# A change to a kernel

A Trainium2 kernel in raw Bass. Each change is traced through the code before it is run; then its result is given, and at the end why.

## The inputs

From the reference program:

~~~python
D_MODEL = 2048
BATCH = 1
SEQ = 256
DEPTH = 1
PLE_DIM = 256
A_HEADS = 16
A_KV_GROUPS = 4
A_REP = A_HEADS // A_KV_GROUPS
HEAD_DIM = 64
A_WIDTH = A_HEADS * HEAD_DIM
A_KV_WIDTH = A_KV_GROUPS * HEAD_DIM
CMP_LEN = 32
CMP_STRIDE = 16
CMP_RATIO = CMP_LEN // CMP_STRIDE
SEL_BLOCK = 64
SEL_TOP_N = 16
WINDOW = 512
Q_BLOCK = 128
FORCE_BONUS = 1000.0
B_WIDTH = D_MODEL // 2
B_GROUPS = 8
B_GROUP_DIM = B_WIDTH // B_GROUPS
B_CHUNK = 128
N_BRANCHES = 2
NEG = -1e30
EPS = 1e-6
IN_SPLITS = [A_WIDTH,
             6 * A_KV_WIDTH,
             3 * A_HEADS,
             A_WIDTH,
             2 * B_WIDTH,
             B_WIDTH,
             N_BRANCHES * D_MODEL]
IN_WIDTH = int(sum(IN_SPLITS))
SPLIT_IDX = [int(c) for c in np.cumsum(IN_SPLITS)[:-1]]
POOL_WIDTH = D_MODEL // 2
POOL_WINDOWS = (2, 4, 8, 16)
POOL_GROUP = POOL_WIDTH // len(POOL_WINDOWS)
LRU_WIDTH = D_MODEL // 2
LRU_HEADS = 8
LRU_HEAD_DIM = LRU_WIDTH // LRU_HEADS
CONV_WIDTH = 4
LRU_C = 8.0
def setup_inputs(seed=0):
    out = dict(first_inputs(seed))
    for name, value in second_inputs(seed + 1).items():
        if name != "x":
            out[name + "_2"] = value
    return out
def setup_inputs(seed=0):
    import zlib
    import numpy as np
    out = dict(_drawn_inputs(seed))
    spreads = {}
    factors = {'cmp_pe_k': 8.0,
     'cmp_w1_k': 2.703,
     'cmp_w2_k': 2.749,
     'cmp_pe_v': 3.517,
     'ln_v_g': 4.116,
     'ln_v_b': 25.263,
     'sgu_b': 3.284,
     'norm1_g_2': 2.744,
     'pool_b_2': 13.698,
     'pool_scale_2': 9.995,
     'gate_a_b_2': 64.0,
     'gate_x_b_2': 53.425,
     'norm_f_g_2': 21.89,
     'conv_b_2': 6.515,
     'norm2_g_2': 24.775}
    for name, (base, spread) in spreads.items():
        noise = np.random.default_rng([zlib.crc32(name.encode()), seed]).standard_normal(out[name].shape)
        drawn = base * np.exp(spread * noise) if base else spread * noise
        out[name] = __import__('jax').numpy.asarray(drawn.astype(out[name].dtype))
    for name, factor in factors.items():
        out[name] = (out[name] * factor).astype(out[name].dtype)
    return out
~~~

## The kernel

This version passes the check below. Parts that the changes do not touch are left out, as marked.

~~~python
from contextlib import ExitStack
import numpy as np
import concourse.bass as bass
from concourse import mybir
P = 128
TOK = 256
HALVES = TOK // P
D = 2048
KT = D // P
HEADS, GROUPS, HD = 16, 4, 64
REP = HEADS // GROUPS
A_WIDTH = HEADS * HD
# ... lines 13 to 23 left out
PEER_HEADS, KEYS, TOPK = 8, 128, 16
# ... lines 25 to 40 left out
QUARTERS = 4
# ... lines 42 to 46 left out
def section_starts():
    start, at = 0, {}
    for name, (panels, _) in SECTIONS.items():
        at[name] = start
# ... lines 51 to 66 left out
    at, col = {}, 0
    for name, rows in VEC_A + VEC_B:
        at[name] = (col, rows)
        col += rows
    return at, col
VEC_AT, VEC_COLS = vec_columns()
VEC_B_ROWS = VEC_COLS - P
ONCE = (
    "x_in", "vec_in", "sgu_in", "cmp_in", "pnat_in", "xnat_in", "wple_in", "blk2_in", "keys_in", "bc2_in", "bcf_in",
    "out_done",
    "ident_ready", "ones_ready", "dist_ready", "half_ready", "zero_ready", "pad_zeroed", "wt_ready",
    "vec_t", "vecs_ready", "xss_ready", "xrt_ready", "xn_ready", "xt_done",
    "xh_ready", "x_ready", "sum_ready", "ss_done", "rt_ready",
    "kv_evac", "gl_ready", "gl_t", "gates_ready", "vt_done", "vall_ready", "dup_done", "kpad_a", "kpad_v",
    "kab_ready", "hid_done", "hid_tanh", "hid_turned", "hid_ready", "kc_done", "kc_ready", "kcdup_done", "kcpad_ready",
    "mean_done", "xc_ready", "vsq_ready", "var_done", "vrt_ready", "y_ready", "yt_done", "vn_ready", "sv_done",
    "sgu_t", "sgu_t_evac", "ob_ready", "pt_t", "pt_ready", "xt2_done", "xt2_ready",
# ... lines 84 to 90 stand in the diff
    "pt_done", "pts_ready", "pv_done", "o_free", "up_done", "x1_ready", "tg_looped", "pg_done", "x2_ready", "h2_ready", "sq_step",
    "top_ready", "ex_done", "idx_ready", "inner_ready", "gel_done", "w_ready",
    "dve_step", "act_step", "pool_step", "uz_step", "soft_step", "top_step", "gel_step",
)
AHEAD = 4
def build(nc, T, out):
    f32, f32r, u32 = mybir.dt.float32, mybir.dt.float32r, mybir.dt.uint32
    ACT, ALU, AX = mybir.ActivationFunctionType, mybir.AluOpType, mybir.AxisListType
    ctx = ExitStack()
    with ctx:
        def sb(name, shape, dt=f32):
            return ctx.enter_context(nc.sbuf_tensor(name, shape, dt))
        S = {n: ctx.enter_context(nc.semaphore(n)) for n in ONCE + LOOPED}
# ... lines 104 to 108 left out
        v_free = [ctx.enter_context(nc.semaphore(f"v_free{s}")) for s in range(4)]
        diag_ready = [ctx.enter_context(nc.semaphore(f"diag_ready{s}")) for s in range(4)]
        with ExitStack() as dense:
            def split(name, *dims):
                return dense.enter_context(nc.sbuf_tensor(name, [P, *dims], f32r))
# ... lines 114 to 117 left out
        RK = sb("RK", [P, 6144])
        RZ = sb("RZ", [P, 12352])
# ... lines 120 to 128 left out
        xnat0 = view(RZ, 0, HALVES, D)
        xsq = [view(RG, 2048, D), view(RK, 0, D)]
# ... lines 131 to 146 left out
        vn = view(RK, 4096, HALVES, BT, P)
        xnat1 = view(RK, 2048, HALVES, D)
# ... lines 149 to 151 left out
        wple = view(RZ, 8256, 2, D)
        pnat = view(RK, 0, HALVES, PLE)
# ... lines 154 to 169 left out
        keysn = view(RK, 0, 2, PEER_HEADS, P)
        keysT = view(RG, 0, 2, PEER_HEADS, KEYS)
        g2bc = view(RG, 2048, D)
        qp = view(RZ, 8256, KT, TOK)
        znat = view(RZ, 4160, HALVES, D)
        ROWS = HALVES * PEER_HEADS
        scores = view(RK, 0, ROWS, 2, KEYS)
        row = view(RK, 4608, 2, KEYS)
        row2 = view(RK, 4864, 2, KEYS)
        cand = view(RK, 5120, TOPK, TOPK)
        cand2 = view(RK, 5376, TOPK, TOPK)
        diag = view(RK, 5632, 4, P)
# ... lines 182 to 188 stand in the diff
                return vbuf[s], v_landed[s], (ROWS - 1) * 64 + 16 * (n + 1), v_free[s], (ROWS - 1) * 4 + 1 + n
            return ubuf[s], u_landed[s], ROWS * 64 + 16 * (n + 1), u_free[s], ROWS * 4 + 1 + n
        ubuf = [view(RAW, (s + 2) % 4 * D, D) for s in range(4)]
        vbuf = [view(EX, (4 + s) * D, D) for s in range(4)]
        stage = view(RZ, 0, HALVES, D)
        ident = sb("ident", [P, P])
        identh = sb("identh", [P, P])
# ... lines 196 to 202 left out
        eps = sb("eps", [P, 2])
# ... lines 204 to 226 left out
        iota16 = sb("iota16", [P, TOPK])
        tv = sb("tv", [P, 2, TOPK])
        ti_u = sb("ti_u", [P, 2, TOPK], u32)
        ti_f = sb("ti_f", [P, 2, TOPK])
        top = sb("top", [P, 2, TOPK])
        pos = sb("pos", [P, TOPK], u32)
        posab = sb("posab", [P, 2, TOPK], u32)
        posf = sb("posf", [P, 2, TOPK])
        pick = sb("pick", [P, 2, TOPK])
        expf = sb("expf", [P, TOPK])
        idxu = sb("idxu", [P, 2, TOPK], u32)
        idxv = sb("idxv", [P, 2, TOPK], u32)
        nm = sb("nm", [P, 2])
        eg = sb("eg", [P, 2, TOPK])
        es = sb("es", [P, 2])
        er = sb("er", [P, 2])
        act = sb("act", [P, 2, TOPK])
        asq = sb("asq", [P, TOPK])
        ain = sb("ain", [P, 2, TOPK])
        ath = sb("ath", [P, 2, TOPK])
# ... lines 247 to 252 stand in the diff
        def bank(b, n=1):
            return PS[:, 512 * b:512 * (b + n)]
        def tiles2(b):
            return bank(b).rearrange("p (t n) -> p t n", t=2)
# ... lines 257 to 283 left out
            def do(self, ins):
                self.n += 1
                ins.then_inc(self.sem, 1)
                self.eng.wait_ge(self.sem, self.n)
        def load_vectors(eng, buf, group):
            r = 0
            for name, rows in group:
                src = vec_rows(name)
                if name.startswith("cmp_pe"):
                    for s in range(2):
                        eng.dma_start(buf[r:r + rows, s * HD:(s + 1) * HD], src).then_inc(S["vec_in"], 16)
                else:
                    eng.dma_start(buf[r:r + rows, :], src).then_inc(S["vec_in"], 16)
                r += rows
        @block.sync
        def _(sp):
            def load(section, j, i, first, second):
                n = STARTS[section] + j
                for u, src in enumerate((first, second)):
                    slot = 2 * (n % 2) + u
                    if n >= 2:
                        sp.wait_ge(S["wl_ready"], quarters_before(section, j, i) + (2 * u + 2 - 2 * QUARTERS))
                    sp.dma_start(raw[:, slot], src).then_inc(w_landed[slot], 16)
            def load_rows(section, j, i, w, cols):
                load(section, j, i, w[:, 0:UNIT_KT, cols], w[:, UNIT_KT:KT, cols])
            for h in range(HALVES):
                sp.dma_start(xnat0[:, h, :], x_v[:, h, :]).then_inc(S["x_in"], 16)
# ... lines 311 to 317 left out
            for j in range(8):
                if j == 2:
                    sp.wait_ge(S["o_free"], 2 * GROUPS + 1)
                    sp.dma_start(sgun, T["sgu_w"][0].rearrange("g t s -> t g s")).then_inc(S["sgu_in"], 16)
                    sp.dma_start(sgub.rearrange("p g n -> p (g n)"), T["sgu_b"][0].rearrange("g t -> (g t)").partition_broadcast(P)).then_inc(S["sgu_in"], 16)
                col = COL_MERGE + (8 + j) * PANEL
                load_rows("merge", j, 0, w_in, slice(col, col + PANEL))
            with sp.Fori(0, 4) as i:
# ... lines 326 to 328 left out
            sp.wait_ge(S["sv_done"], 4)
            for h in range(HALVES):
                sp.dma_start(xnat1[:, h, :], x_v[:, h, :]).then_inc(S["xnat_in"], 16)
            sp.wait_ge(S["x_ready"], 4 * STAGES["branches"] + 2)
            sp.dma_start(pnat, T["p"][0][0].rearrange("(h p) d -> p h d", p=P)).then_inc(S["pnat_in"], 16)
            with sp.Fori(0, 4) as i:
                for j in range(2):
                    load_rows("out", j, i, w_out, bass.ds(i * (2 * PANEL) + j * PANEL, PANEL))
            sp.wait_ge(S["x_ready"], 4 * STAGES["merged"] + 4)
            sp.dma_start(wple, w_ple).then_inc(S["wple_in"], 16)
            sp.dma_start(poolw, T["pool_w_2"][0].rearrange("g (k p) n -> p g k n", p=P)).then_inc(S["blk2_in"], 16)
            sp.dma_start(gaw, T["gate_a_w_2"][0].rearrange("h p n -> p h n")).then_inc(S["blk2_in"], 16)
            sp.dma_start(gxw, T["gate_x_w_2"][0].rearrange("h p n -> p h n")).then_inc(S["blk2_in"], 16)
            with sp.Fori(0, 4) as i:
                for j in range(2):
                    load_rows("ple", j, i, w_gate, bass.ds(i * (2 * PANEL) + j * PANEL, PANEL))
            for n, col in enumerate((B_WIDTH, 0, 2 * B_WIDTH)):
                for j in range(4):
                    load_rows("in2", 4 * n + j, 0, w_in2, slice(col + j * PANEL, col + (j + 1) * PANEL))
            with sp.Fori(0, 4) as i:
                for j in range(2):
                    load_rows("out2", j, i, w_out2, bass.ds(i * (2 * PANEL) + j * PANEL, PANEL))
            sp.wait_ge(S["lru_y"], 4)
            sp.wait_ge(S["pool_y"], 4)
            for s, name in enumerate(("peer_keys1_2", "peer_keys2_2")):
                sp.dma_start(keysn[:, s], T[name][0].rearrange("h k d -> k h d")).then_inc(S["keys_in"], 16)
            sp.dma_start(g2bc, T["norm2_g_2"][0].partition_broadcast(P)).then_inc(S["bc2_in"], 16)
            for j in range(8):
                load_rows("wq", j, 0, w_q, slice(j * PANEL, (j + 1) * PANEL))
# ... lines 358 to 367 stand in the diff
            line.do(g.memset(ident[:], 0.0))
            g.affine_select(out=ident[:], in_=ident[:], compare_op=ALU.not_equal, fill=1.0, base=0,
                            pattern=[[-1, P]], channel_multiplier=1).then_inc(S["ident_ready"], 1)
            g.memset(ones[:], 1.0).then_inc(S["ones_ready"], 1)
            g.memset(eps[:, 0:1], EPS).then_inc(S["ones_ready"], 1)
            g.memset(eps[:, 1:2], 4 * EPS).then_inc(S["ones_ready"], 1)
# ... lines 374 to 380 left out
            for s in range(2):
                v = dup[:, s, :].rearrange("p (a n) -> p a n", a=2)
                line.do(g.affine_select(out=v, in_=v, compare_op=ALU.not_equal, fill=1.0, base=-HD * s,
                                        pattern=[[0, 2], [-1, HD]], channel_multiplier=1))
            for s in range(2):
                line.do(g.memset(half[s * HD:(s + 1) * HD, s:s + 1], 1.0))
# ... lines 387 to 389 left out
            for at, reps, n, step, base in parts:
                v = dist[:, at:at + reps * n].rearrange("p (a n) -> p a n", a=reps)
                line.do(g.iota(v, pattern=[[0, reps], [step, n]], base=base, channel_multiplier=-1,
                               allow_small_or_imprecise_dtypes=True))
                line.do(g.affine_select(out=v, in_=v, compare_op=ALU.is_ge, fill=MASKED, base=-base,
                                        pattern=[[0, reps], [-step, n]], channel_multiplier=1))
            line.do(g.memset(cmask[:], 1.0))
            for s, base in enumerate((CMP_LEN - 1, CMP_LEN - 1 - P)):
                v = cmask[:, s * NCP:(s + 1) * NCP]
                line.do(g.affine_select(out=v, in_=v, compare_op=ALU.is_ge, fill=0.0, base=-base,
                                        pattern=[[-CMP_STRIDE, NCP]], channel_multiplier=1))
            for h in range(HEADS):
                line.do(g.memset(slopes[:, h:h + 1], float(np.float32(2.0) ** np.float32(-8.0 * (h + 1) / HEADS))))
            line.do(g.iota(iota16[:], pattern=[[1, TOPK]], base=0, channel_multiplier=0,
                           allow_small_or_imprecise_dtypes=True))
            line.do(g.memset(identh[:], 0.0))
            g.affine_select(out=identh[:], in_=identh[:], compare_op=ALU.not_equal, fill=0.5, base=0,
# ... lines 407 to 422 left out
            def stepper(before, i, per):
                count = [0]
                def step(ins):
                    count[0] += 1
                    ins.then_inc(S["sq_step"], 1)
                    g.wait_ge(S["sq_step"], i * per + (before + count[0]))
# ... lines 429 to 447 left out
            c1, _ = VEC_AT["final_g"]
# ... lines 449 to 475 left out
            for s in range(4):
                g.sem_inc(u_free[s], 1)
                g.sem_inc(v_free[s], 1)
            def gather(table, buf, landed, free, idx, r, par, k):
                s = k % 4
                g.wait_ge(free[s], r * 4 + (k // 4 + 1))
                g.nop(nofuse=True)
                g.indirect_dma_start(buf[s], None, table,
                                     bass.IndirectOffsetOnAxis(ap=idx[:, par, k:k + 1], axis=0)).then_inc(landed[s], 16)
# ... lines 485 to 505 left out
            g.wait_ge(S["idx_ready"], ROWS * 2)
            for k in range(TOPK):
                buf, landed, _, free, at = last_slot(k)
                g.wait_ge(free, at)
                g.nop(nofuse=True)
                g.indirect_dma_start(buf, None, peer_v, bass.IndirectOffsetOnAxis(ap=idxv[:, 1, k:k + 1], axis=0)).then_inc(landed, 16)
        @block.scalar
        def _(a):
            line = Line(a, S["act_step"])
# ... lines 515 to 544 left out
            a.wait_ge(S["x_in"], 16 * HALVES)
            a.activation(xsq[0], xnat0[:, 0, :], ACT.Square, accum_out=ssn[:, 0:1]).then_inc(S["xss_ready"], 1)
            a.wait_ge(S["xss_ready"], HALVES)
            a.wait_ge(S["ones_ready"], 3)
            a.activation(rtn[:], ssn[:], ACT.Sqrt, scale=1.0 / D, bias=eps[:, 0:1]).then_inc(S["xrt_ready"], 1)
            a.wait_ge(S["xrt_ready"], 2)
            a.activation(xnat0[:, 1, :], xnat0[:, 1, :], ACT.Copy, scale=rsn[:, 1:2]).then_inc(S["xn_ready"], 1)
# ... lines 552 to 558 left out
            for j in range(4):
# ... lines 560 to 562 left out
                a.activation(qT[:, 2 * j:2 * j + 2, :], tiles2(b), ACT.Copy, scale=HD ** -0.5).then_inc(bank_free[b], 1)
# ... lines 564 to 569 left out
            for j in range(6):
# ... lines 571 to 576 left out
                if j == 3:
                    for s in range(2):
                        a.wait_ge(S["hid_done"], s + 1)
                        a.activation(hidt[:, s, :], bank(2 + s)[0:SPANS, 0:P], ACT.Tanh, scale=0.5).then_inc(S["hid_tanh"], 1)
            for j in range(2):
                a.wait_ge(S["dup_done"], j + 1)
                for par in range(2):
                    a.activation(kpad[:, par, 0, 2 * j:2 * j + 2, :], tiles2(4 + j), ACT.Copy,
                                 scale=half[:, par:par + 1]).then_inc(S["kpad_a"], 1)
            with a.Fori(0, GROUPS) as i:
                for j in range(6):
# ... lines 588 to 590 left out
                    if j in (1, 5):
                        a.activation(th[:, b, :], bank(b), ACT.Tanh, scale=0.5).then_inc(S["th_ready"], 1)
                    elif j in (0, 2):
                        a.activation(th[:, b, :], bank(b), ACT.Square).then_inc(S["th_ready"], 1)
                        a.wait_ge(S["gin_ready"], i * 2 + (j // 2 + 1))
                        a.activation(th[:, b, :], gin[:], ACT.Tanh, scale=GELU_S * GELU_C).then_inc(S["th_ready"], 1)
# ... lines 597 to 609 left out
                    if j < 4:
                        a.wait_ge(S["t_ready"], i * 4 + (j + 1))
                        segments = ((0, TOK), (TOK, TOK), (512, P), (640, P), (768, NCP), (784, NCP))
                        for n, (at, size) in enumerate(segments):
                            ins = a.activation(eT[:, at:at + size], sT[:, at:at + size], ACT.Exp, bias=nmx[:, n:n + 1],
                                               accum_out=sums[:, n:n + 1])
# ... lines 616 to 619 left out
            for j in range(7):
# ... lines 621 to 623 left out
                if j == 0:
                    a.wait_ge(S["xc_ready"], 1)
                    a.activation(vsq, vT, ACT.Square).then_inc(S["vsq_ready"], 1)
                if j == 1:
                    a.wait_ge(S["var_done"], 1)
                    a.activation(rt[:], bank(3)[:, 0:TOK], ACT.Sqrt, scale=1.0 / B_WIDTH, bias=eps[:, 1:2]).then_inc(S["vrt_ready"], 1)
# ... lines 630 to 666 left out
            a.activation(lruC[:, 8:16], lruC[:, 0:8], ACT.Exp, scale=-1.0).then_inc(S["lam_u"], 1)
# ... lines 668 to 673 left out
            def ple_gate(j, i):
                b = bank_of("ple", j)
                a.activation(th[:, b, :], bank(b), ACT.Tanh, scale=0.5).then_inc(S["tg_looped"], 1)
# ... lines 677 to 688 left out
            def gates(heads):
                for h in heads:
                    a.wait_ge(S["gate_mm"], h + 1)
                    a.activation(trT[:, h, :], bank(2 + h % 4)[:, 0:TOK], ACT.Tanh, scale=0.5, bias=lruC[:, 40 + h:41 + h]).then_inc(S["gate_evac"], 1)
# ... lines 693 to 702 left out
            for j in range(12):
# ... lines 704 to 721 left out
                if j == 0:
                    a.wait_ge(S["ss_done"], 1)
                    a.activation(rt[:], bank(7)[:, 0:TOK], ACT.Sqrt, scale=1.0 / D, bias=eps[:, 0:1]).then_inc(S["rt_ready"], 1)
                    a.wait_ge(S["ss2_ready"], 1)
                    a.activation(rt[:], gin[:, 0:TOK], ACT.Sqrt, scale=1.0 / D, bias=eps[:, 0:1]).then_inc(S["rt_ready"], 1)
                if j == 6:
                    a.wait_ge(S["lam_ready"], 1)
                if j >= 8:
# ... lines 730 to 734 left out
                    a.activation(t, gT[j - 8], ACT.Square).then_inc(S["th_ready"], 1)
                    a.wait_ge(S["gin_ready"], 2 * GROUPS + j - 7)
                    a.activation(th[:, b, :], gin[:], ACT.Tanh, scale=GELU_S * GELU_C).then_inc(S["th_ready"], 1)
                if j == 9:
                    a.wait_ge(S["mult2_ready"], 1)
                    a.activation(multT, multT, ACT.Sqrt).then_inc(S["mult_ready"], 1)
# ... lines 741 to 755 left out
            def token_norm(hf):
                a.wait_ge(S["h2t_done"], hf + 1)
                a.activation(znat[:, hf, :], bank(2, 4), ACT.Square, accum_out=ssn[:, hf:hf + 1]).then_inc(S["ssn_ready"], 1)
                a.wait_ge(S["ssn_ready"], hf + 1)
                a.activation(rtn[:, hf:hf + 1], ssn[:, hf:hf + 1], ACT.Sqrt, scale=1.0 / D, bias=eps[:, 0:1]).then_inc(S["rtn_ready"], 1)
            def key_scores(h):
                a.wait_ge(S["sc_done"], h + 1)
                a.activation(scores[:, 0:ROWS].rearrange("p (f h) s k -> p f h (s k)", f=HALVES)[:, :, h, :], tiles2(6 + h % 2),
                             ACT.Copy).then_inc(S["sc_evac"], 1)
            for j in range(8):
                if j < 7:
                    split_next("wq", j)
                if j == 0:
                    a.wait_ge(S["ss_done"], 2)
                    a.activation(rt[:], bank(7)[:, 0:TOK], ACT.Sqrt, scale=1.0 / D, bias=eps[:, 0:1]).then_inc(S["rt_ready"], 1)
# ... lines 771 to 776 left out
            def expo(par, count):
                a.wait_ge(S["top_ready"], count)
                a.activation(eg[:, par, :], top[:, par, :], ACT.Exp, bias=nm[:, par:par + 1],
                             accum_out=es[:, par:par + 1]).then_inc(S["ex_done"], 1)
            expo(0, 1)
            def weight_row(hf, r, par, last=False):
                if not last:
                    expo(1 - par, r + 2)
                a.wait_ge(S["inner_ready"], r + 1)
                a.activation(ath[:, par, :], ain[:, par, :], ACT.Tanh, scale=GELU_S * GELU_C).then_inc(S["gel_done"], 1)
# ... lines 787 to 797 stand in the diff
            for hf in range(HALVES):
                with a.Fori(0, PEER_HEADS // 2 - hf) as i:
# ... lines 800 to 811 stand in the diff
            do = line.do
            def split_next(section, j, i=0, ahead=1, quarters=range(QUARTERS)):
                n, before = STARTS[section] + j + ahead, quarters_before(section, j + ahead, i)
                for q in quarters:
                    slot, at = 2 * (n % 2) + q // 2, QUARTER_KT * (q % 2)
# ... lines 817 to 827 left out
            def last_panel(section, j, i, chunk, evac=None):
                split_next(section, j, i, quarters=range(3))
                chunk(0)
                if evac is not None:
                    evac()
                chunk(1)
                chunk(2)
                split_next(section, j, i, quarters=(3,))
                chunk(3)
            def done(section, j, i=0):
                v.wait_ge(S["w_used"], quarters_before(section, j + 1, i))
            v.wait_ge(S["x_in"], 16 * HALVES)
            v.tensor_tensor_reduce(out=xsq[1], in0=xnat0[:, 1, :], in1=xnat0[:, 1, :], scale=1.0, scalar=0.0, op0=ALU.mult, op1=ALU.add,
                                   accum_out=ssn[:, 1:2]).then_inc(S["xss_ready"], 1)
            v.wait_ge(S["xrt_ready"], 1)
            v.reciprocal(rsn[:], rtn[:]).then_inc(S["xrt_ready"], 1)
            v.wait_ge(S["xrt_ready"], 2)
            v.tensor_scalar(xnat0[:, 0, :], xnat0[:, 0, :], rsn[:, 0:1], None, ALU.mult).then_inc(S["xn_ready"], 1)
# ... lines 846 to 856 left out
            for j in range(6):
                split_next("kv", j)
                if j == 1:
                    v.wait_ge(S["gl_t"], 1)
                    for seg, (branch, tile) in enumerate(((1, 1), (2, 1), (1, 0), (2, 0), (0, 0), (0, 1))):
                        src = bank(7)[:, tile * 64 + branch * HEADS:tile * 64 + (branch + 1) * HEADS]
                        v.tensor_scalar(gates[:, :, seg], src, 1.0, 0.5, ALU.add, ALU.mult).then_inc(S["gates_ready"], 1)
# ... lines 864 to 879 left out
                if j in (1, 2):
                    s, name = j - 1, ("cmp_pe_k", "cmp_pe_v")[j - 1]
                    v.wait_ge(S["kv_evac"], s + 1)
                    c, _ = VEC_AT[name]
                    for part in range(2):
                        pe = vecs[:, c + part * CMP_STRIDE:c + (part + 1) * CMP_STRIDE]
                        v.tensor_tensor(
                            kab[:, 2 * s + part].rearrange("p t (n l) -> p (t n) l", l=CMP_STRIDE),
                            kvT[:, s].rearrange("p t (n l) -> p (t n) l", l=CMP_STRIDE),
                            pe.unsqueeze(1).to_broadcast([P, 2 * TOK // CMP_STRIDE, CMP_STRIDE]), ALU.add).then_inc(S["kab_ready"], 1)
# ... lines 890 to 911 left out
            with v.Fori(0, GROUPS) as i:
# ... lines 913 to 919 left out
                for j in range(6):
# ... lines 921 to 924 left out
                    if j in (0, 2):
                        first = 3 * (j // 2) + 1
                        v.wait_ge(S["th_ready"], i * 6 + first)
                        v.scalar_tensor_tensor(gin[:], t, 1.0 / GELU_C, bank(b), op0=ALU.add, op1=ALU.mult).then_inc(S["gin_ready"], 1)
                        v.wait_ge(S["th_ready"], i * 6 + (first + 1))
                        v.scalar_tensor_tensor((uT, vT)[j // 2][:, pair, :], t.rearrange("p (t n) -> p t n", t=2),
                                               1.0, tiles2(b), op0=ALU.add, op1=ALU.mult).then_inc(bank_free[b], 1)
# ... lines 932 to 942 left out
                    if j < 4:
                        h = j
                        v.wait_ge(S["s_done"], i * 4 + (h + 1))
                        v.scalar_tensor_tensor(sT, dist[:], slcur[:, h:h + 1], pS[:, 0:800], op0=ALU.mult, op1=ALU.add).then_inc(S["s_free"], 1)
# ... lines 947 to 952 left out
                        v.reciprocal(fac[:], sums[:]).then_inc(S["soft_step"], 1)
# ... lines 954 to 962 left out
            v.scalar_tensor_tensor(vT, bank(2)[:, 0:TOK].unsqueeze(1).to_broadcast([P, BT, TOK]), -1.0 / B_WIDTH, vT,
                                   op0=ALU.mult, op1=ALU.add).then_inc(S["xc_ready"], 1)
            for j in range(7):
                split_next("merge", j)
                if j == 1:
# ... lines 968 to 970 left out
                    for n in range(BT):
                        v.tensor_scalar(vT[:, n, :], vT[:, n, :], vec("ln_v_g", n), vec("ln_v_b", n), ALU.mult, ALU.add).then_inc(S["y_ready"], 1)
# ... lines 973 to 987 left out
            def merged(j, i):
# ... lines 989 to 995 left out
                v.tensor_tensor(mergedT[:, bass.ds(i * 4 + 2 * j, 2), :], t1, t2, ALU.add).then_inc(S["up_done"], 1)
# ... lines 997 to 1004 left out
            def x1(j, i):
# ... lines 1006 to 1009 left out
                v.scalar_tensor_tensor(x, tiles2(b), 0.5, x, op0=ALU.mult, op1=ALU.add).then_inc(bank_free[b], 1)
# ... lines 1011 to 1038 left out
            def x2(j, i):
# ... lines 1040 to 1047 left out
                v.scalar_tensor_tensor(x2T[:, cols, :], g1, 0.5, x1T[:, cols, :], op0=ALU.mult, op1=ALU.add).then_inc(S["x2_ready"], 1)
# ... lines 1049 to 1080 left out
            v.reciprocal(inv16[:], inv16[:]).then_inc(S["inv_ready"], 1)
# ... lines 1082 to 1109 left out
            def gate(j):
# ... lines 1111 to 1116 left out
                v.scalar_tensor_tensor(g2, t, 1.0 / GELU_C, g, op0=ALU.add, op1=ALU.mult).then_inc(S["gin_ready"], 1)
                v.wait_ge(S["th_ready"], 6 * GROUPS + 2 * (j - 8) + 2)
                v.scalar_tensor_tensor(g, t, 1.0, g, op0=ALU.add, op1=ALU.mult).then_inc(S["uz_step"], 1)
# ... lines 1120 to 1124 left out
            v.scalar_tensor_tensor(multT, trT, 1.0, multT, op0=ALU.add, op1=ALU.mult).then_inc(S["mult2_ready"], 1)
# ... lines 1126 to 1154 left out
            def h2(j, i):
# ... lines 1156 to 1158 left out
                v.tensor_tensor(h2T[:, cols, :], tiles2(b), x2T[:, cols, :], ALU.add).then_inc(bank_free[b], 1)
# ... lines 1160 to 1169 left out
            def token_norm(hf):
                v.wait_ge(S["rtn_ready"], hf + 1)
# ... lines 1172 to 1176 left out
            def choose(r, par, before, piece):
# ... lines 1178 to 1206 left out
                if piece == 4:
                    step(v.tensor_tensor(cand, tv[:, 0, :].unsqueeze(2).to_broadcast([P, TOPK, TOPK]),
                                         tv[:, 1, :].unsqueeze(1).to_broadcast([P, TOPK, TOPK]), ALU.add))
# ... lines 1210 to 1226 left out
                if piece == 10:
                    picked(1)
                    step(v.scalar_tensor_tensor(expf[:], pick[:, 0, :], float(KEYS), pick[:, 1, :], op0=ALU.mult, op1=ALU.add))
            for j in range(8):
                if j < 7:
                    split_next("wq", j)
                if j == 0:
                    v.wait_ge(S["rt_ready"], 3)
                    do(v.reciprocal(rstd[:], rt[:]))
# ... lines 1236 to 1240 left out
                if 1 <= j:
                    v.wait_ge(S["sc_evac"], 1 if j < 5 else 2)
# ... lines 1243 to 1245 left out
                    do(v.tensor_copy(idxu[:, j // 5, :], expf[:]))
                    v.sem_inc(S["idx_ready"], 1)
                if j == 4:
                    do(v.tensor_copy(idxv[:, 0, :], expf[:]))
# ... lines 1250 to 1255 stand in the diff
                    if k == 0 and not first:
                        v.wait_ge(v_free[3], r * 4 - 3)
                        v.tensor_copy(idxv[:, par, :], idxu[:, par, :]).then_inc(S["idx_ready"], 1)
                        v.wait_ge(S["idx_ready"], r * 2 + 2)
                    if k <= 10 and not first and not last:
                        choose(r + 1, 1 - par, r * CHOOSE + CHOOSE, k)
                    if k == 11 and not first and not last:
# ... lines 1263 to 1267 left out
                    v.tensor_tensor_reduce(out=junk[k % 2], in0=ubuf[s], in1=znat[:, hf, :], scale=1.0, scalar=0.0,
                                           op0=ALU.mult, op1=ALU.add, accum_out=act[:, par, k:k + 1]).then_inc(u_free[s], 1)
# ... lines 1270 to 1272 left out
                v.scalar_tensor_tensor(ain[:, par, :], asq[:], 1.0 / GELU_C, act[:, par, :], op0=ALU.add, op1=ALU.mult)\
                    .then_inc(S["inner_ready"], 1)
                v.wait_ge(S["ex_done"], r + 1)
                v.reciprocal(er[:, par:par + 1], es[:, par:par + 1]).then_inc(S["gel_step"], 1)
# ... lines 1277 to 1281 left out
                v.scalar_tensor_tensor(wk[:, par, :], ath[:, par, :], 1.0, agx[:, par, :], op0=ALU.add, op1=ALU.mult)\
# ... lines 1283 to 1285 left out
            with v.Fori(1, PEER_HEADS // 2) as i:
                for par in range(2):
                    expert_row(0, i * 2 + par, par)
            with v.Fori(PEER_HEADS // 2, PEER_HEADS - 1) as i:
                for par in range(2):
                    expert_row(1, i * 2 + par, par)
            expert_row(1, ROWS - 2, 0)
# ... lines 1293 to 1313 stand in the diff
            pe.sem_inc(S["s_free"], 1)
            pe.sem_inc(S["o_free"], 1)
            pe.sem_inc(S["pv_done"], AHEAD)
            def product(section, j, i=0, operand=None, tiles=2, outs=None):
                b = bank_of(section, j)
# ... lines 1319 to 1321 left out
                for q in range(QUARTERS):
# ... lines 1323 to 1325 left out
                    last = q == QUARTERS - 1 or (outs is not None and q == 1)
                    def parts(pairs, begins, ends):
                        for k in range(QUARTER_KT):
                            n = QUARTER_KT * q + k
                            for t in range(tiles):
                                c = slice(t * P, (t + 1) * P)
                                for m, (w, x) in enumerate(pairs):
                                    ins = mm(o[:, t, :], w[:, q, k, c], x[:, n, :], start=(begins and k == t == m == 0),
                                             stop=(ends and k == QUARTER_KT - 1 and m == len(pairs) - 1), skip_group_check=True)
                        return ins
                    if operand is None:
                        ins = parts(((WH, XH), (WH, XL), (WL, XH)), first, last)
                    else:
# ... lines 1339 to 1341 left out
                        ins = parts(((WH, XL),), False, last)
                    ins.then_inc(S["w_used"], 1)
            def mean_square(n, halves):
                pe.wait_ge(S["sum_ready"], n + 1)
                for m in range(halves):
                    for t in range(2):
                        ins = mm(bank(7)[:, m * TOK:(m + 1) * TOK], ones[:], acc[:, m, t, :], start=(t == 0), stop=(t == 1), skip_group_check=True)
# ... lines 1349 to 1353 left out
            pe.wait_ge(S["xn_ready"], HALVES)
# ... lines 1355 to 1365 left out
            for j in range(6):
# ... lines 1367 to 1387 left out
                if j == 5:
                    pe.wait_ge(S["hid_ready"], 3)
                    mm(bank(4)[:, 0:2 * NC_BLOCKS], w2bd[:, 0, :], hid[:, 0, :], start=True, stop=True).then_inc(S["kc_done"], 1)
# ... lines 1391 to 1419 left out
            with pe.Fori(0, GROUPS) as i:
                def head_scores(h):
# ... lines 1422 to 1430 left out
                    mm(pS[:, 784:800], q1, kc, start=True, stop=True).then_inc(S["s_done"], 1)
# ... lines 1432 to 1437 left out
                def head_values(h):
# ... lines 1439 to 1443 left out
                    for n, (at, size, src) in enumerate(((0, TOK, 0), (P, P, 512), (0, TOK, TOK), (P, P, 640))):
                        mm(pO[:, at:at + size], vcur[:, n, cols], pts[:, src:src + size], start=(par == 0 and n == 0), stop=False,
                           skip_group_check=True)
# ... lines 1447 to 1507 left out
            pe.wait_ge(S["xnat_in"], 16 * HALVES)
# ... lines 1509 to 1534 left out
            for j in range(12):
# ... lines 1536 to 1538 left out
                if j == 6:
                    pe.wait_ge(S["blk2_in"], 48)
                    for h in range(BT):
# ... lines 1542 to 1545 left out
                        mm(bank(2 + h % 4)[:, TOK:2 * TOK], gxw[:, h, :], xcT[:, h, :], start=True, stop=True).then_inc(S["gate_mm"], 1)
# ... lines 1547 to 1567 left out
            def key_scores(h):
# ... lines 1569 to 1571 left out
                if h >= 2:
                    pe.wait_ge(S["sc_evac"], h - 1)
                for hf in range(HALVES):
                    for s in range(2):
                        ins = mm(tiles2(6 + h % 2)[:, hf, s * KEYS:(s + 1) * KEYS], qp[:, 2 * h + s, hf * P:(hf + 1) * P], keysT[:, s, h, :],
                                 start=True, stop=True, skip_group_check=True)
# ... lines 1578 to 1591 left out
            pe.wait_ge(S["sc_evac"], PEER_HEADS)
            pe.wait_ge(S["znat_ready"], HALVES)
            for hf in range(HALVES):
                token_order(hf, 4 * hf)
            def combine(hf, left, right):
                for c in range(4):
                    ins = mm(bank(4 * hf + c), left, right[:, 512 * c:512 * (c + 1)], start=False, stop=True, skip_group_check=True)
                return ins
            def value_row(hf, r):
                for k in range(TOPK):
                    s = k % 4
                    pe.wait_ge(diag_ready[s], r * 4 + (k // 4 + 1))
                    pe.wait_ge(v_landed[s], r * 64 + 16 * (k // 4 + 1))
                    combine(hf, diag[:, s, :], vbuf[s]).then_inc(v_free[s], 1)
            for hf in range(HALVES):
                with pe.Fori(0, PEER_HEADS // 2 - hf) as i:
# ... lines 1608 to 1624 stand in the diff
        "gate_x_b_2", "lru_lambda_2", "w_out_2", "norm2_g_2", "peer_wq_2", "peer_keys1_2", "peer_keys2_2", "peer_u_2",
        "peer_v_2", "norm_f_g_2"]
def kernel(**inputs):
    import concourse.bacc as bacc
    from concourse.bass_utils import run_bass_kernel_spmd
# ... lines 1630 to 1635 left out
    out = nc.dram_tensor("out", (1, TOK, D), mybir.dt.float32, kind="ExternalOutput").ap()
# ... lines 1637 to 1639 left out
~~~

## The check

Each version is built for the chip and then run in the instruction-level simulator with its race detector on. The run must end, and the outputs must be finite and agree with the reference within bounds. A version can fail by a data race, a semaphore race, a deadlock, NaN or inf, wrong values, a read of memory that it has not written, or a refusal by the build. The simulator fills memory that was never written with NaN and refuses most reads of bytes that still belong to an earlier tile. The race detector takes semaphore waits and drains, with what follows from them, as order. Queue order serves between TensorE's matmuls and transposes, except in the row-tile case below; on another engine it does not order a compute instruction's write after an earlier compute instruction's read, whatever the distance. It also counts as data races, when nothing orders them, two engines on one PSUM bank and 32-partition quadrant, reads included; two matmuls from different row tiles of one tiling mode into one bank and quadrant; and two Pool instructions in which different Q7 cores both read or both write the same 16 partitions, the cores being counted from each operand's start partition. A wait on an engine's compute instruction covers its earlier compute instructions. Most reads of SBUF or PSUM bytes last written under another tensor's name are refused, padding included.

## Change 1, to the kernel above

~~~diff
--- before.py
+++ after.py
@@ -84,7 +84,7 @@
     "ss2_ready", "rs1_ready", "res_ready", "gx_ready", "pooled", "pool_mm", "pool_y", "xc2_ready", "lam_u", "lam_ready",
     "lam_abs", "inv_ready", "gate_mm", "gate_evac", "rates_ready", "mult2_ready", "mult_ready", "lru_y",
     "keys_t", "keys_evac", "h2t_done", "ssn_ready", "rtn_ready", "znat_ready", "sc_done",
-    "sc_evac", "fin_sq", "fin_rt", "fin_out",
+    "sc_evac", "fin_sq", "fin_rt", "fin_x", "fin_out",
 )
 LOOPED = (
     "wh_ready", "wl_ready", "w_used", "qv_ready", "th_ready", "gin_ready", "oa_ready", "s_done", "s_free", "t_ready", "exp_done", "e_ready",
@@ -182,7 +182,13 @@
         junk = [view(EX, 0, D), view(EX, D, D)]
         gfbc = view(EX, 2 * D, D)
         vacc = junk[0]
-        ON_DVE = (1, 3)
+        ON_DVE = (1, 3, 5, 7, 9, 11, 14)
+        ON_PE = [k for k in range(TOPK) if k not in ON_DVE]
+        CHUNKS = 4
+        def diags(k):
+            return (ROWS - 1) * 4 + len([n for n in ON_PE if n % 4 == k % 4 and n <= k])
+        def chunk(x, c):
+            return x[:, D // CHUNKS * c:D // CHUNKS * (c + 1)]
         def last_slot(k):
             s, n = k % 4, k // 8
             if k % 8 < 4:
@@ -247,6 +253,7 @@
         agx = sb("agx", [P, 2, TOPK])
         wk = sb("wk", [P, 2, TOPK])
         ssn = sb("ssn", [P, 2])
+        ssc = sb("ssc", [P, CHUNKS])
         rtn = sb("rtn", [P, 2])
         rsn = sb("rsn", [P, 2])
         PS = ctx.enter_context(nc.psum_tensor("PS", [P, 4096], f32))
@@ -358,10 +365,13 @@
             sp.wait_ge(S["w_used"], QUARTERS * PANELS)
             sp.dma_start(gfbc, T["norm_f_g_2"].partition_broadcast(P)).then_inc(S["bcf_in"], 16)
             out_v = out[0].rearrange("(h p) d -> p h d", p=P)
-            for h in range(HALVES):
-                sp.wait_ge(S["fin_out"], h + 1)
-                sp.dma_start(out_v[:, h, :], stage[:, h, :]).then_inc(S["out_done"], 16)
-            sp.wait_ge(S["out_done"], 16 * HALVES)
+            sp.wait_ge(S["fin_out"], 1)
+            sp.dma_start(out_v[:, 0, :], stage[:, 0, :]).then_inc(S["out_done"], 16)
+            for n in range(2):
+                span = slice(D // 2 * n, D // 2 * (n + 1))
+                sp.wait_ge(S["fin_out"], 1 + CHUNKS // 2 * (n + 1))
+                sp.dma_start(out_v[:, 1, span], stage[:, 1, span]).then_inc(S["out_done"], 16)
+            sp.wait_ge(S["out_done"], 16 * 3)
         @block.gpsimd
         def _(g):
             line = Line(g, S["pool_step"])
@@ -787,11 +797,13 @@
                 a.wait_ge(S["w_ready"], r + 1)
                 for k in range(TOPK):
                     s = k % 4
-                    if last and s in ON_DVE:
+                    if last and k in ON_DVE:
                         continue
-                    if last and k >= 4:
+                    if last and k - 4 in ON_PE:
                         _, _, _, free, at = last_slot(k - 4)
                         a.wait_ge(free, at + 1)
+                    elif last:
+                        a.wait_ge(v_free[s], (ROWS - 1) * 4 + 1)
                     else:
                         a.wait_ge(v_free[s], r * 4 + (k // 4 + 1))
                     a.activation(diag[:, s, :], identh[:], ACT.Copy, scale=wk[:, par, k:k + 1]).then_inc(diag_ready[s], 1)
@@ -800,12 +812,18 @@
                     for par in range(2):
                         weight_row(hf, i * 2 + (PEER_HEADS * hf + par), par)
             weight_row(1, ROWS - 2, 0)
+            def root(hf):
+                a.activation(rtn[:, hf:hf + 1], ssn[:, hf:hf + 1], ACT.Sqrt, scale=1.0 / D, bias=eps[:, 0:1]).then_inc(S["fin_rt"], 1)
+            a.wait_ge(v_free[2], PEER_HEADS * 4 + 1)
+            line.do(a.activation(stage[:, 0, :], bank(0, 4), ACT.Square, accum_out=ssn[:, 0:1]))
+            root(0)
             weight_row(1, ROWS - 1, 1, last=True)
-            for hf in range(HALVES):
-                a.wait_ge(v_free[2], (PEER_HEADS * 4 + 1, (ROWS - 1) * 4 + 4)[hf])
-                a.activation(stage[:, hf, :], bank(4 * hf, 4), ACT.Square, accum_out=ssn[:, hf:hf + 1]).then_inc(S["fin_sq"], 1)
-                a.wait_ge(S["fin_sq"], hf + 1)
-                a.activation(rtn[:, hf:hf + 1], ssn[:, hf:hf + 1], ACT.Sqrt, scale=1.0 / D, bias=eps[:, 0:1]).then_inc(S["fin_rt"], 1)
+            for c in range(CHUNKS):
+                a.wait_ge(S["fin_x"], c + 1)
+                ins = a.activation(chunk(junk[1], c), chunk(stage[:, 1, :], c), ACT.Square, accum_out=ssc[:, c:c + 1])
+            ins.then_inc(S["fin_sq"], 1)
+            a.wait_ge(S["fin_x"], CHUNKS + 1)
+            root(1)
         @block.vector
         def _(v):
             line = Line(v, S["dve_step"])
@@ -1250,6 +1268,9 @@
                     v.sem_inc(S["idx_ready"], 1)
             v.wait_ge(S["sc_evac"], PEER_HEADS)
             v.wait_ge(S["znat_ready"], 2)
+            def scaled(hf, c, n, x):
+                span = slice(D // CHUNKS * c, D // CHUNKS * (c + n))
+                return v.scalar_tensor_tensor(stage[:, hf, span], x[:, span], rsn[:, hf:hf + 1], gfbc[:, span], op0=ALU.mult, op1=ALU.mult)
             def expert_row(hf, r, par, first=False, last=False):
                 for k in range(TOPK):
                     s = k % 4
@@ -1293,21 +1314,29 @@
             expert_row(1, ROWS - 1, 1, last=True)
             v.wait_ge(S["w_ready"], ROWS)
             v.wait_ge(u_free[2], ROWS * 4 + 1)
-            for k in range(TOPK):
-                if k % 4 in ON_DVE:
-                    buf, landed, count, free, at = last_slot(k)
-                    v.wait_ge(landed, count)
-                    if k == ON_DVE[0]:
-                        v.tensor_scalar(vacc, buf, wk[:, 1, k:k + 1], None, ALU.mult).then_inc(free, 1)
-                    else:
-                        v.scalar_tensor_tensor(vacc, buf, wk[:, 1, k:k + 1], vacc, op0=ALU.mult, op1=ALU.add).then_inc(free, 1)
-                    v.wait_ge(free, at + 1)
-            for hf in range(HALVES):
-                v.wait_ge(S["fin_rt"], hf + 1)
-                do(v.reciprocal(rsn[:, hf:hf + 1], rtn[:, hf:hf + 1]))
-                v.wait_ge(S["bcf_in"], 16)
-                v.scalar_tensor_tensor(stage[:, hf, :], bank(4 * hf, 4), rsn[:, hf:hf + 1], gfbc, op0=ALU.mult, op1=ALU.mult)\
-                    .then_inc(S["fin_out"], 1)
+            for k in ON_DVE:
+                buf, landed, count, free, at = last_slot(k)
+                v.wait_ge(landed, count)
+                if k == ON_DVE[0]:
+                    v.tensor_scalar(vacc, buf, wk[:, 1, k:k + 1], None, ALU.mult).then_inc(free, 1)
+                else:
+                    v.scalar_tensor_tensor(vacc, buf, wk[:, 1, k:k + 1], vacc, op0=ALU.mult, op1=ALU.add).then_inc(free, 1)
+                v.wait_ge(free, at + 1)
+                if k == 7:
+                    v.wait_ge(S["fin_rt"], 1)
+                    do(v.reciprocal(rsn[:, 0:1], rtn[:, 0:1]))
+                    v.wait_ge(S["bcf_in"], 16)
+                    scaled(0, 0, CHUNKS, bank(0, 4)).then_inc(S["fin_out"], 1)
+            _, _, _, free, at = last_slot(TOPK - 1)
+            for c in range(CHUNKS):
+                v.wait_ge(free, at + c + 1)
+                v.scalar_tensor_tensor(chunk(stage[:, 1, :], c), chunk(vacc, c), 0.5, bank(4 + c), op0=ALU.mult, op1=ALU.add).then_inc(S["fin_x"], 1)
+            v.wait_ge(S["fin_sq"], 1)
+            v.tensor_reduce(ssn[:, 1:2], ssc[:], AX.X, ALU.add).then_inc(S["fin_x"], 1)
+            v.wait_ge(S["fin_rt"], HALVES)
+            do(v.reciprocal(rsn[:, 1:2], rtn[:, 1:2]))
+            for c in range(CHUNKS):
+                scaled(1, c, 1, stage[:, 1, :]).then_inc(S["fin_out"], 1)
         @block.tensor
         def _(pe):
             mm, tr = nc.tensor.matmul, nc.tensor.transpose
@@ -1608,17 +1637,14 @@
                     for par in range(2):
                         value_row(hf, i * 2 + (PEER_HEADS * hf + par))
             value_row(1, ROWS - 2)
-            for k in range(TOPK):
-                s = k % 4
-                if s not in ON_DVE:
-                    buf, landed, count, free, _ = last_slot(k)
-                    pe.wait_ge(diag_ready[s], (ROWS - 1) * 4 + (k // 4 + 1))
-                    pe.wait_ge(landed, count)
-                    combine(1, diag[:, s, :], buf).then_inc(free, 1)
-            for k in (TOPK - 3, TOPK - 1):
-                _, _, _, free, at = last_slot(k)
-                pe.wait_ge(free, at + 1)
-            combine(1, identh[:], vacc).then_inc(v_free[2], 1)
+            for k in ON_PE:
+                buf, landed, count, free, _ = last_slot(k)
+                pe.wait_ge(diag_ready[k % 4], diags(k))
+                pe.wait_ge(landed, count)
+                if k < TOPK - 1:
+                    combine(1, diag[:, k % 4, :], buf).then_inc(free, 1)
+            for c in range(CHUNKS):
+                mm(bank(4 + c), diag[:, 3, :], chunk(buf, c), start=False, stop=True, skip_group_check=True).then_inc(free, 1)
 _INS = ["x", "p", "norm_g", "w_in", "cmp_pe_k", "cmp_w1_k", "cmp_w2_k", "cmp_pe_v", "cmp_w1_v", "cmp_w2_v", "ln_v_g",
         "ln_v_b", "sgu_w", "sgu_b", "w_up_a", "w_up_b", "w_out", "w_ple", "w_ple_gate", "final_g", "norm1_g_2", "w_in_2",
         "pool_w_2", "pool_b_2", "pool_scale_2", "conv_w_2", "conv_b_2", "gate_a_w_2", "gate_a_b_2", "gate_x_w_2",
~~~

### Trace

1. Diff in order.
   - Semaphores: `fin_x` is added.
   - Tables: `ON_DVE` becomes k = 1,3,5,7,9,11,14, so `ON_PE` = 0,2,4,6,8,10,12,13,15. `CHUNKS`, `diags` and `chunk` are added.
   - Storage: `ssc` [P,4] f32 is added.
   - Sync: three output DMAs on `fin_out` 1, 3, 5, with `out_done` 48.
   - Scalar: new waits for the `diag` slots of the last row. Half 0's square and root move before the last `weight_row`. Half 1's squares come from `stage` into `junk[1]`.
   - Vector: `scaled` is added. Half 0 is finished after k = 7. Half 1 is merged as 0.5*vacc + banks 4..7 in chunks.
   - Tensor: the `ON_PE` loop, then four separate matmuls for k = 15. The `identh` x `vacc` combine is gone.

2. `last_slot`, with ROWS = 16.
   - k 0..3 use vbuf[s], landed 976, free at 61. k 8..11 use vbuf[s], 992, at 62.
   - k 4..7 use ubuf[s], 1040, at 65. k 12..15 use ubuf[s], 1056, at 66.
   - Before the last value row, v_free is 1 + 15*4 = 61. After all score rows, u_free is 1 + 64 = 65. Both agree with `at`.

3. Does every gather get its free count?
   - Gathers 8 and 10 need v_free[0], v_free[2] >= 62, from PE k = 0, 2. Gathers 9 and 11 need v_free[1], v_free[3] >= 62, from DVE k = 1, 3.
   - Gathers 12 and 14 need u_free[0], u_free[2] >= 66, from PE k = 4, 6. Gathers 13 and 15 need u_free[1], u_free[3] >= 66, from DVE k = 5, 7.
   - Each buffer's second user may be another engine than its first (ubuf[2]: PE k = 6, DVE k = 14; ubuf[1]: DVE 5, PE 13). The second increment follows `landed`, which follows the gather, which follows the first increment. The increments are therefore ordered, and no wait can be met by the wrong one.

4. Diag slots.
   - ACT writes slot 0 for k = 0,4,8,12, slot 2 for 2,6,10, slot 1 for 13 and slot 3 for 15.
   - `diags` gives 61,62,63,64 / 61,62,63 / 61 / 61. This matches ACT's increments above 60.
   - Overwrites: k = 4 waits v_free[0] >= 62, k = 8 u_free[0] >= 66, k = 12 v_free[0] >= 63, k = 6 v_free[2] >= 62, k = 10 u_free[2] >= 66. Each names the PE combine that read the slot.
   - For k = 13, k-4 = 9 is not in `ON_PE`, so v_free[1] >= 61 is waited for. The 61st count is row 14's k = 13 matmul, the previous reader of slot 1. For k = 15 the same holds with v_free[3]. DVE's k = 1 increment only takes v_free[1] from 61 to 62, so it cannot stand in for the 61st.

5. Could ACT square banks 0..3 too early? `v_free[2]` >= 33 proves only row 7, k = 14, while k = 15 of row 7 still writes those banks. Before it, however, `weight_row(1, ROWS - 2, 0)` waits `v_free[s], r * 4 + (k // 4 + 1)`, that is v_free[3] >= 60 at r = 14. This count lies past row 7's 33rd, so row 7 is complete. PE now writes only banks 4..7, so no bank is shared.

6. Half 0's other bytes. `stage[:, 0]` is RZ 0..2047; `znat` begins at 4160 and `qp` at 8256, so both are clear of it. The layout of `h2T` is not printed; the PE reads of `token_order` precede all value rows, and the v_free waits cover them. `ssn[:, 0:1]` and `rtn[:, 0:1]` were last used in `token_norm`, before `znat_ready`; DVE waits for that before every row, and ACT's `w_ready` waits follow. The square is followed by a wait in `line.do` before `root(0)`, so the accumulator read is ordered. Other uses of ACT's `line` are left out.

7. DVE after k = 7: `fin_rt` >= 1. Is there a cycle? ACT reaches `root(0)` with no need of row 15's values. DVE's row 15 needs `ex_done` 16, which `expo` issues in `weight_row` 14, before the square. Row 15's `gel_done` comes after `root(0)` in ACT order, and nothing in `root(0)` waits for DVE. `bcf_in` depends on SP and `w_used` only. DVE's pause holds gathers 9's and 11's users back, but the gathers themselves need only k = 1 and 3, already done. ACT goes on, DVE resumes, and no cycle remains.
   `scaled(0, 0, 4, bank(0, 4))` has one PSUM and one SBUF tensor input, with rsn awaited by `do`. It overwrites ACT's square output after `fin_rt`. That is ordered.

8. Accumulation. k = 1 initialises `vacc` after u_free[2] >= 65, which is row 15's k = 14 write of junk[0]. PE's k = 6 raises u_free[2] only after a gather that itself needs 65. Each k then waits at+1: 62, 62, 66, 66, 63, 63, and for k = 14 67. The last is reached because PE k = 6 gives 66 and DVE gives 67.

9. PE tail. For k = 15 the loop only waits: diag_ready[3] >= 61 and u_landed[3] >= 1056. `buf` stays ubuf[3]. Four matmuls of 512 columns go to banks 4..7, taking u_free[3] from 66 to 67..70. DVE's `at + c + 1` gives 67..70. When DVE reads bank 4+c, PE may still write bank 5+c, a different bank. MATMULs complete in program order, as the Trainium skill's tensor engine page states, so earlier combines into the bank are finished too.

10. Half 1 value: diag carries 0.5*wk through `identh`, while `vacc` carries wk sums and receives 0.5 in the merge. All sixteen k appear once. The `identh` combine gave the same 0.5 factor, so the arithmetic is kept.

11. Half 1 norm. ACT waits `fin_x` c+1, reads the chunk of stage, and writes `junk[1]`. Its last DVE writer, row 15's k = 15 reduce, is an earlier DVE instruction than the `fin_x` one, and is covered. All four ssc columns are written. Only the last square increments `fin_sq`, but a wait on it covers the first three. DVE reduces ssc into ssn[:, 1:2] (`fin_x` 5), ACT roots (`fin_rt` 2), and DVE takes the reciprocal with `do`. The in-place `scaled(1, c, ...)` reads stage chunks written by DVE itself; `fin_sq` follows `fin_x` 4, so that read-after-write is ordered, and so is ACT's read before the overwrite. The argument order `AX.X, ALU.add` cannot be compared with a printed call.

12. Output. `fin_out` counts 1, then 2..5. The waits are 1, 3 and 5, covering columns 0..1023 and 1024..2047. Each DMA's source is complete and disjoint from later writes. Three DMAs of 16 make 48.

13. Names and space. `last_panel` has a parameter `chunk`, local to it; whether hidden lines of the vector block bind `chunk` is not visible. `ssc` adds 16 bytes of data per partition, and the total cannot be formed.

14. Weighing: no printed line gives a fault. The riskiest new access is ACT's early read of banks 0..3, closed by the v_free[3] >= 60 wait of `weight_row` 14. Next comes the chunk read beside PE, closed by u_free[3] 67..70. The remaining risk lies in hidden name bindings and ACT's step counter. The forecast is a pass.

Verdict before the run: it passes the check (chance of passing: 88 in 100).

### Result

The version passed the check. It also gave the right result on a Trainium2 chip.

## Why change 1 passed

A near version deadlocked:

~~~text
DeadlockException: Deadlock detected!
simulate(): machine quiescent with 5 timeline(s) still parked — deadlock:
  The program has branches, so an instruction said to be still to come may never run.
  Core 0: SP is stuck at I-14042 (UnconditionalBranch, just after kernel.py:372): out_done (Sem111) is 48 and must be >= 80. Everything found on this core that adds to it has run; SP I-503 (DMACopy, kernel.py:372) is the last in program order.
[cut]
~~~

From that version to this one:

~~~diff
--- before.py
+++ after.py
@@ -368,8 +368,9 @@
             sp.wait_ge(S["fin_out"], 1)
             sp.dma_start(out_v[:, 0, :], stage[:, 0, :]).then_inc(S["out_done"], 16)
-            for c in range(0, CHUNKS, 2):
-                sp.wait_ge(S["fin_out"], c + 2)
-                sp.dma_start(chunk(out_v[:, 1, :], c), chunk(stage[:, 1, :], c)).then_inc(S["out_done"], 16)
-            sp.wait_ge(S["out_done"], 16 * (1 + CHUNKS))
+            for n in range(2):
+                span = slice(D // 2 * n, D // 2 * (n + 1))
+                sp.wait_ge(S["fin_out"], 1 + CHUNKS // 2 * (n + 1))
+                sp.dma_start(out_v[:, 1, span], stage[:, 1, span]).then_inc(S["out_done"], 16)
+            sp.wait_ge(S["out_done"], 16 * 3)
         @block.gpsimd
         def _(g):
~~~

The easiest place to break is SP's last wait against the output DMAs that feed it. Three DMAs run: half 0, then two for half 1. Each adds 16, so `out_done` ends at 48, and `sp.wait_ge(S["out_done"], 16 * 3)` asks for 48. The waits on `fin_out` are 1, 3 and 5. DVE adds one for half 0 and one per chunk of half 1, so both chunks of each 1024-column `span` are written before it is sent.

The near version looped over `range(0, CHUNKS, 2)`, which is two trips, but waited for `16 * (1 + CHUNKS)`, which is 80. Its message states this: `out_done` "is 48 and must be >= 80", and everything that adds to it has run. Each trip also sent a single 512-column chunk, c = 0 and c = 2, so chunks 1 and 3 would have stayed unwritten in `out` had only the count been changed (not run).

The deciding rule comes from the code and the message: a wait must not exceed the sum of its increments. The Trainium skill's DMA page supports the 16 per DMA.

Elsewhere, the early square of banks 0 to 3 is kept safe by the `v_free[3]` wait for 60 in `weight_row(1, ROWS - 2, 0)`, and the chunk merge by `u_free[3]` at 67 to 70.

The trace in hindsight. The forecast was right. Step 12 decides the place where the near version failed: three DMAs, `fin_out` at 1, 3 and 5, `out_done` at 48. Steps 4, 5, 8 and 9 close the other large risks; their counts recompute, among them `diags` 61 to 64, `v_free[3]` 60 against 33, `vacc` waits up to 67 and `u_free[3]` 67 to 70. 

Steps 6, 11 and 13 left doubts that rest on left-out lines: ACT's other uses of `line`, the layout of `h2T`, the `tensor_reduce` argument order, a hidden binding of `chunk`, and the space total. The pass in the check and the right result on the chip settle them for this version.

To carry over. When an output store is split into several DMAs, count the loop's actual trips, set the final semaphore wait to 16 times the number of DMAs, and check that their spans cover every column and that each waits for all chunks it sends.
